# A change to a kernel

A Trainium2 kernel in Tile for eight cores. Each change is traced through the code before it is run; then its result is given, and at the end why.

## The inputs

From the reference program:

~~~python
D_MODEL = 1024
BATCH = 1
SEQ = 2048
DEPTH = 1
DN_HEADS = 4
DN_HEAD_DIM = 128
DN_WIDTH = DN_HEADS * DN_HEAD_DIM
CONV_WIDTH = 4
CHUNK = 64
SWA_Q_HEADS = 8
SWA_KV_HEADS = 2
SWA_HEAD_DIM = 64
SWA_GROUP = SWA_Q_HEADS // SWA_KV_HEADS
SWA_WIDTH = SWA_Q_HEADS * SWA_HEAD_DIM
SWA_KV_WIDTH = SWA_KV_HEADS * SWA_HEAD_DIM
WINDOW = 128
ROPE_THETA = 500000.0
ROPE_DIM = SWA_HEAD_DIM // 4
N_BRANCH = 2
BRANCH_WIDTH = DN_WIDTH
DEEPNORM_ALPHA = (2.0 * DEPTH) ** 0.25
DEEPNORM_BETA = (8.0 * DEPTH) ** -0.25
LN_EPS = 1e-5
NORM_EPS = 1e-6
IN_SIZES = (DN_WIDTH, DN_WIDTH, DN_WIDTH,
            DN_WIDTH,
            DN_HEADS, DN_HEADS,
            SWA_WIDTH, SWA_KV_WIDTH, SWA_KV_WIDTH,
            SWA_WIDTH,
            D_MODEL, D_MODEL)
IN_COLS = sum(IN_SIZES)
IN_OFFSETS = tuple(int(o) for o in np.cumsum(IN_SIZES)[:-1])
kernel_name = "hybrid_gdn_swa_sink_deepnorm"
_drawn_inputs = setup_float32
def setup_float32(seed: int = 0) -> dict:
    key = jax.random.key(0)
    ks = jax.random.split(key, 11)
    x = jax.random.normal(ks[0], (BATCH, SEQ, D_MODEL), jnp.float32)
    seg_scale = (1.0, 1.0, DEEPNORM_BETA, 1.0, 1.0, 1.0, 1.0, 1.0, DEEPNORM_BETA, 1.0, 1.0, 1.0)
    col_scale = np.concatenate([np.full((n,), sc, np.float32) for n, sc in zip(IN_SIZES, seg_scale)])
    w_in = (jax.random.normal(ks[1], (DEPTH, D_MODEL, IN_COLS), jnp.float32)
            * (D_MODEL ** -0.5) * jnp.asarray(col_scale, jnp.float32))
    conv_w = jax.random.normal(ks[2], (DEPTH, CONV_WIDTH, 3 * DN_WIDTH), jnp.float32) * (CONV_WIDTH ** -0.5)
    a_log = jnp.log(jax.random.uniform(ks[3], (DEPTH, DN_HEADS), jnp.float32, minval=1.0, maxval=16.0))
    dt = jnp.exp(jax.random.uniform(ks[4], (DEPTH, DN_HEADS), jnp.float32,
                                    minval=float(np.log(1e-3)), maxval=float(np.log(1e-1))))
    dt_bias = dt + jnp.log(-jnp.expm1(-dt))
    dn_norm_w = 1.0 + 0.02 * jax.random.normal(ks[5], (DEPTH, DN_HEAD_DIM), jnp.float32)
    sinks = 0.5 * jax.random.normal(ks[6], (DEPTH, SWA_Q_HEADS), jnp.float32)
    w_branch = (jax.random.normal(ks[7], (DEPTH, N_BRANCH, BRANCH_WIDTH, D_MODEL), jnp.float32)
                * (BRANCH_WIDTH ** -0.5) * DEEPNORM_BETA)
    w_out = jax.random.normal(ks[8], (DEPTH, D_MODEL, D_MODEL), jnp.float32) * (D_MODEL ** -0.5) * DEEPNORM_BETA
    ln_g = 1.0 + 0.02 * jax.random.normal(ks[9], (DEPTH, D_MODEL), jnp.float32)
    ln_b = 0.02 * jax.random.normal(ks[10], (DEPTH, D_MODEL), jnp.float32)
    return {"x": x, "w_in": w_in, "conv_w": conv_w, "a_log": a_log, "dt_bias": dt_bias,
            "dn_norm_w": dn_norm_w, "sinks": sinks, "w_branch": w_branch, "w_out": w_out,
            "ln_g": ln_g, "ln_b": ln_b}
def setup_float32(seed=0):
    import zlib
    import numpy as np
    out = dict(_drawn_inputs(seed))
    spreads = {}
    factors = {'dt_bias': 2.81, 'dn_norm_w': 33.106, 'sinks': 64.0, 'ln_g': 8.12, 'ln_b': 8.323}
    for name, (base, spread) in spreads.items():
        noise = np.random.default_rng([zlib.crc32(name.encode()), seed]).standard_normal(out[name].shape)
        drawn = base * np.exp(spread * noise) if base else spread * noise
        out[name] = jnp.asarray(drawn.astype(out[name].dtype))
    for name, factor in factors.items():
        out[name] = (out[name] * factor).astype(out[name].dtype)
    return out
def setup_inputs():
    return {k: jnp.asarray(v).astype(jnp.bfloat16) for k, v in setup_float32(0).items()}
~~~

## The kernel

This version passes the check below.

~~~python
import numpy as np
import ml_dtypes
from concourse import bass, mybir
from concourse.replica_groups import get_cc_xor_peer_info
BF = mybir.dt.bfloat16
F32 = mybir.dt.float32
I32 = mybir.dt.int32
ACTF = mybir.ActivationFunctionType
ALU = mybir.AluOpType
AX = mybir.AxisListType
NEG = -1.0e30
ALPHA = 2.0 ** 0.25
GROUPS = [list(range(8))]
SEQ = 2048
LEVELS = [1, 2, 4, 8, 16, 32, 64]
CQ, CK, CV, CZ, CB, CSQ, CSK, CSZ, CGA, CGB = 0, 512, 1024, 1536, 2048, 2056, 2568, 2824, 3336, 4360
def input_shard_spec():
    return {}
def _bf(a):
    return np.ascontiguousarray(np.asarray(a, np.float32).astype(ml_dtypes.bfloat16))
def _consts():
    j = np.arange(128)[:, None]
    i = np.arange(128)[None, :]
    blocks = []
    for s in LEVELS:
        m = (i // (2 * s) == j // (2 * s)) & ((i // s) % 2 == 1) & ((j // s) % 2 == 0)
        blocks.append(np.where(m if s == 1 else m.T, -1.0, 0.0))
    blocks.append(np.where(i >= j, 0.0, NEG))
    prev = np.where(i > j, 0.0, NEG)
    own = np.where(i <= j, 0.0, NEG)
    blocks += [prev, own]
    cb = _bf(np.concatenate(blocks, axis=1))
    tri = np.where(j <= i, 1.0, 0.0).astype(np.float32)
    mask0 = np.stack([np.concatenate([np.full((128, 128), NEG) if c == 0 else prev, own], axis=1) for c in range(8)])
    inv = np.float32(500000.0) ** (-np.arange(0, 16, 2, dtype=np.float32) / np.float32(16))
    ang = np.arange(SEQ, dtype=np.float32)[:, None] * inv[None, :]
    cs = np.concatenate([np.cos(ang), np.cos(ang), np.sin(ang), np.sin(ang)], axis=1).astype(np.float32)
    per = np.zeros((8, 128, 96), np.float32)
    flag = np.ones((8, 128, 1), np.float32)
    flag[0] = 0.0
    for c in range(8):
        for t in range(3):
            r0 = (c * 256 - 128 + t * 128) % SEQ
            per[c, :, t * 32:(t + 1) * 32] = cs[r0:r0 + 128]
    return _bf(np.eye(128)), cb, tri, _bf(mask0.reshape(8 * 128, 256)), per.reshape(8 * 128, 96), flag.reshape(8 * 128, 1)
def build(tc, ins, outs, tap=None):
    nc = tc.nc
    out = outs[0]
    V, S, G, T = nc.vector, nc.scalar, nc.gpsimd, nc.tensor
    pid = nc.partition_id()
    id_np, cb_np, tri_np, mask0_np, per_np, flag_np = _consts()
    id_d = nc.inline_tensor(id_np, name="k_id")
    cb_d = nc.inline_tensor(cb_np, name="k_cb")
    sel_np = np.zeros((24, 8, 128), np.float32)
    for i in range(24):
        sel_np[i, i % 8, :] = 1.0
    sel_d = nc.inline_tensor(_bf(sel_np), name="k_sel")
    tri_d = nc.inline_tensor(tri_np, name="k_tri")
    m0_d = nc.inline_tensor(mask0_np, name="k_m0")
    per_d = nc.inline_tensor(per_np, name="k_per")
    flag_d = nc.inline_tensor(flag_np, name="k_flag")
    x = ins["x"][0]
    w_in = ins["w_in"][0].rearrange("(k p) c -> p k c", p=128)
    wo_d = ins["w_out"][0]
    with (
        tc.sbuf_pool(name="main", bufs=1) as P,
        tc.sbuf_pool(name="wts", bufs=1) as W,
        tc.sbuf_pool(name="zone", bufs=1) as Z,
        tc.sbuf_pool(name="rot", bufs=2) as R,
        tc.psum_pool(name="psj", bufs=2) as PJ,
        tc.psum_pool(name="psg", bufs=3) as PG,
        tc.psum_pool(name="pst", bufs=1) as PT,
        tc.psum_pool(name="psa", bufs=2) as PA,
    ):
        def sb(shape, dt, name):
            return P.tile(shape, dt, name=name, tag=name)
        def zt(shape, dt, name, off):
            return Z.tile(shape, dt, name=name, tag=name, offset=off)
        def rot(shape, dt, tag):
            return R.tile(shape, dt, name=tag, tag=tag, bufs={"f5": 4, "b5": 5, "b10": 4, "hT": 4}.get(tag, 2))
        def pj():
            return PJ.tile([128, 512], F32, name="pj", tag="pj")
        def pg():
            return PG.tile([128, 512], F32, name="pg", tag="pg")
        def pt():
            return PT.tile([128, 1024], BF, name="pt", tag="pt")
        def pgbf():
            return PG.tile([128, 1024], BF, name="pg", tag="pg")
        def pa():
            return PA.tile([128, 512], F32, name="pa", tag="pa")
        def pabf():
            return PA.tile([128, 1024], BF, name="pa", tag="pa")
        def rsqrt(y, a, n):
            G.tensor_tensor(out=y[:], in0=a[:], in1=mhalf[:, 0:n], op=ALU.pow)
        sd, ad_, gd = nc.sync.dma_start, nc.scalar.dma_start, nc.gpsimd.dma_start
        xr = sb([128, 2, 1024], BF, "xr")
        xh = rot([128, 1024], BF, "b10")
        idn = sb([128, 128], BF, "idn")
        wq = W.tile([128, 8, 1536], BF, name="wq", tag="wq", offset=0)
        per = sb([128, 96], F32, "per")
        flag = sb([128, 1], F32, "flag")
        cwr = sb([49, 128], BF, "cwr")
        wba = sb([128, 8, 8], BF, "wba")
        ad = sb([128, 16], BF, "ad")
        tri = sb([128, 128], F32, "tri")
        cb = sb([128, 10 * 128], BF, "cb")
        sel = zt([128, 8, 128], BF, "sel", 8192)
        G.memset(sel[:].rearrange("p a b -> p (a b)"), 0.0)
        m0 = sb([128, 256], BF, "m0")
        ad_(out=idn[:], in_=id_d[:])
        for t in range(2):
            sd(out=xr[:, t, :], in_=x[bass.ds(pid * 256 + t * 128, 128), :])
        sd(out=xh[:], in_=x[bass.ds((pid * 256 + (SEQ - 128)) % SEQ, 128), :])
        sd(out=wq[:, :, 512:768], in_=w_in[:, :, 512:768])
        sd(out=wba[:], in_=w_in[:, :, CB:CB + 8])
        sd(out=per[:], in_=per_d[bass.ds(pid * 128, 128), :])
        ad_(out=cwr[0:48, :], in_=ins["conv_w"][0].rearrange("k (t p) -> (k t) p", p=128))
        ad_(out=cwr[48:49, :], in_=ins["dn_norm_w"][:])
        gd(out=flag[:], in_=flag_d[bass.ds(pid * 128, 128), :])
        gd(out=ad[:, 0:4], in_=ins["a_log"][:].to_broadcast([128, 4]))
        gd(out=ad[:, 4:8], in_=ins["dt_bias"][:].to_broadcast([128, 4]))
        gd(out=tri[:], in_=tri_d[:])
        sd(out=wq[:, :, 768:1024], in_=w_in[:, :, 768:1024])
        gd(out=sel[0:24], in_=sel_d[:])
        gd(out=ad[:, 8:16], in_=ins["sinks"][:].to_broadcast([128, 8]))
        gd(out=m0[:], in_=m0_d[bass.ds(pid * 128, 128), :])
        sd(out=cb[:], in_=cb_d[:])
        for a, b in [(1024, 1536), (0, 512)]:
            sd(out=wq[:, :, a:b], in_=w_in[:, :, a:b])
        ws = W.tile([128, 8, 1280], BF, name="ws", tag="ws", offset=24576)
        sd(out=ws[:, :, 512:768], in_=w_in[:, :, CSK:CSK + 256])
        sd(out=ws[:, :, 0:512], in_=w_in[:, :, CSQ:CSQ + 512])
        sd(out=ws[:, :, 768:1280], in_=w_in[:, :, CSZ:CSZ + 512])
        wz = W.tile([128, 8, 512], BF, name="wz", tag="wz", offset=45056)
        sd(out=wz[:], in_=w_in[:, :, CZ:CZ + 512])
        wga = W.tile([128, 8, 1024], BF, name="wga", tag="wga", offset=0)
        wgb = W.tile([128, 8, 1024], BF, name="wgb", tag="wgb", offset=53248)
        sd(out=wgb[:], in_=w_in[:, :, CGB:CGB + 1024])
        sd(out=wga[:], in_=w_in[:, :, CGA:CGA + 1024])
        wbr = W.tile([128, 8, 1024], BF, name="wbr", tag="wbr", offset=16384)
        sd(out=wbr[:], in_=ins["w_branch"][0].rearrange("n (k p) d -> p (n k) d", p=128))
        wo = W.tile([128, 8, 1024], BF, name="wo", tag="wo", offset=32768)
        sd(out=wo[:], in_=wo_d.rearrange("(k p) d -> p k d", p=128))
        ident = idn[:]
        lmask = [cb[:, 128 * i:128 * (1 + i)] for i in range(7)]
        dmask = cb[:, 896:1024]
        smask = cb[:, 1024:1280]
        order = tc.manual_schedule(engines={mybir.EngineType.PE})
        order.__enter__()
        ones_b = sb([128, 1], BF, "ones_b")
        V.memset(ones_b[:], 1.0)
        ones_f = sb([128, 128], F32, "ones_f")
        V.memset(ones_f[:], 1.0)
        mhalf = sb([128, 16], F32, "mhalf")
        V.memset(mhalf[:], -0.5)
        wm = zt([128, 512], BF, "wm", 10240)
        V.memset(wm[:], 0.0)
        pw = pj()
        for _ in range(6):
            T.matmul(pw[:], lhsT=wm[:, 0:128], rhs=wm[:], start=True, stop=True)
        adf = sb([128, 16], F32, "adf")
        G.tensor_copy(out=adf[:, 0:8], in_=ad[:, 0:8])
        PN = []
        for c in range(2):
            Pn = zt([128, 6, 4, 128], BF, f"P{c}", 30720 + 6144 * c)
            G.memset(Pn[:].rearrange("p a h d -> p (a h d)"), 0.0)
            PN.append(Pn)
        kTz = sb([128, 2, 2, 384], BF, "kTz")
        G.memset(kTz[:].rearrange("p a b c -> p (a b c)"), 0.0)
        vx = sb([128, 3, 2, 65], BF, "vx")
        G.memset(vx[:].rearrange("p a b c -> p (a b c)"), 1.0)
        sp = sb([128, 16, 8], BF, "sp")
        G.memset(sp[:].rearrange("p a b -> p (a b)"), 0.0)
        xT = sb([128, 8, 384], BF, "xT")
        def xpose(t):
            p = (pgbf, pt, pabf)[t]()
            for k in range(8):
                T.transpose(out=p[:, k * 128:(k + 1) * 128], in_=(xh[:, k * 128:(k + 1) * 128] if t == 0 else xr[:, t - 1, k * 128:(k + 1) * 128]), identity=ident)
            src = p[:].rearrange("p (k r) -> p k r", k=8)
            dst = xT[:, :, t * 128:(t + 1) * 128]
            if t == 0:
                V.tensor_scalar_mul(out=dst, in0=src, scalar1=flag[:])
            elif t == 2:
                V.tensor_copy(out=dst, in_=src)
            else:
                S.copy(out=dst, in_=src)
        xpose(1)
        xpose(2)
        xpose(0)
        cw = sb([128, 49], F32, "cw")
        dnw = sb([128, 1], F32, "dnw")
        def conv_weights():
            pcw = pabf()
            T.transpose(out=pcw[:, 0:49], in_=cwr[:], identity=ident[0:49, 0:49])
            V.tensor_copy(out=cw[:], in_=pcw[:, 0:49])
            V.tensor_scalar_mul(out=dnw[:], in0=cw[:, 48:49], scalar1=0.25 / ALPHA)
        dg = zt([128, 8, 4, 128], BF, "dg", 0)
        def diag(t):
            for k in range(4):
                w1 = cw[:, k * 12 + t:k * 12 + t + 1]
                if k < 3 or t in (4, 5, 6, 7):
                    V.tensor_scalar_mul(out=dg[:, t - 4, k, :], in0=ident, scalar1=w1)
                else:
                    S.activation(out=dg[:, t - 4, k, :], in_=ident, func=ACTF.Copy, scale=w1)
        qkv = zt([128, 12, 256], BF, "qkv", 12288)
        torder = [4, 5, 6, 7, 8, 9, 10, 11, 0, 1, 2, 3]
        hts, pcs = {}, {}
        def proj(n):
            t = torder[n]
            ph = pj()
            for k in range(8):
                T.matmul(ph[:, 0:259], lhsT=wq[:, k, t * 128:(t + 1) * 128], rhs=xT[:, k, 125:384], start=(k == 0), stop=(k == 7))
            hts[n] = rot([128, 259], BF, "hT")
            (V.tensor_copy if n < 4 else S.copy)(out=hts[n][:], in_=ph[:, 0:259])
            if 0 < n < 8:
                diag(t)
        def conv(n):
            t, m = torder[n], n % 2
            if m == 0:
                pcs[n // 2] = pa() if n < 8 else rot([128, 512], F32, "f5")
            pc = pcs[n // 2]
            ms = slice(m * 256, (m + 1) * 256)
            if n < 8:
                for k in range(4):
                    T.matmul(pc[:, ms], lhsT=dg[:, t - 4, k, :], rhs=hts[n][:, k:k + 256], start=(k == 0), stop=(k == 3))
            else:
                V.tensor_scalar_mul(out=pc[:, ms], in0=hts[n][:, 0:256], scalar1=cw[:, t:t + 1])
                for k in range(1, 4):
                    V.scalar_tensor_tensor(out=pc[:, ms], in0=hts[n][:, k:k + 256], scalar=cw[:, k * 12 + t:k * 12 + t + 1], in1=pc[:, ms], op0=ALU.mult, op1=ALU.add)
            if m == 1:
                th = rot([128, 512], F32, "f5")
                S.activation(out=th[:], in_=pc[:], func=ACTF.Tanh, scale=0.5)
                V.scalar_tensor_tensor(out=qkv[:, t - 1:t + 1, :].rearrange("p t r -> p (t r)"), in0=th[:], scalar=1.0, in1=pc[:], op0=ALU.add, op1=ALU.mult)
        sinkf = adf[:, 8:16]
        beta = sb([128, 2, 4], F32, "beta")
        g = sb([128, 2, 4], F32, "g")
        g8 = g[:].rearrange("p t h -> p (t h)")
        b8 = beta[:].rearrange("p t h -> p (t h)")
        ee = sb([128, 3, 8], F32, "ee")
        ngc = sb([128, 8], F32, "ngc")
        eg, egl, el = ee[:, 0, :], ee[:, 1, :], ee[:, 2, :]
        decT = []
        gc = sb([128, 16], F32, "gc")
        def ba():
            pba = pg()
            for t in range(2):
                for k in range(8):
                    T.matmul(pba[:, t * 8:t * 8 + 8], lhsT=xT[:, k, (t + 1) * 128:(t + 2) * 128], rhs=wba[:, k, :], start=(k == 0), stop=(k == 7))
            pbv = pba[:, 0:16].rearrange("p (t c) -> p t c", t=2)
            u = sb([128, 2, 4], F32, "u")
            V.tensor_tensor(out=u[:], in0=pbv[:, :, 4:8], in1=adf[:, 4:8].unsqueeze(1).to_broadcast([128, 2, 4]), op=ALU.add)
            ua = sb([128, 2, 4], F32, "ua")
            S.activation(out=ua[:], in_=u[:], func=ACTF.Abs)
            S.activation(out=ua[:], in_=ua[:], func=ACTF.Exp, scale=-1.0)
            S.activation(out=beta[:], in_=pbv[:, :, 0:4], func=ACTF.Exp, scale=-1.0)
            ea = sb([128, 4], F32, "ea")
            S.activation(out=ea[:], in_=adf[:, 0:4], func=ACTF.Exp)
            S.activation(out=ua[:], in_=ua[:], func=ACTF.Ln, bias=1.0)
            V.scalar_tensor_tensor(out=ua[:], in0=u[:], scalar=0.0, in1=ua[:], op0=ALU.max, op1=ALU.add)
            V.scalar_tensor_tensor(out=g[:], in0=ua[:], scalar=-1.0, in1=ea[:].unsqueeze(1).to_broadcast([128, 2, 4]), op0=ALU.mult, op1=ALU.mult)
            V.tensor_scalar_add(out=beta[:], in0=beta[:], scalar1=1.0)
            V.reciprocal(out=beta[:], in_=beta[:])
        def cums():
            pgc = pg()
            T.matmul(pgc[:, 0:8], lhsT=tri[:], rhs=g8, start=True, stop=True)
            T.matmul(pgc[:, 8:16], lhsT=ones_f[:], rhs=g8, start=True, stop=True)
            V.tensor_copy(out=gc[:], in_=pgc[:, 0:16])
            V.tensor_scalar_mul(out=ngc[:], in0=gc[:, 0:8], scalar1=-1.0)
            V.tensor_sub(out=ee[:, 2, :], in0=gc[:, 8:16], in1=gc[:, 0:8])
            V.tensor_copy(out=ee[:, 0:2, :], in_=gc[:].rearrange("p (a b) -> p a b", a=2))
            S.activation(out=ee[:], in_=ee[:], func=ACTF.Exp)
        gT = sb([128, 128], BF, "gT")
        def gsplit():
            r1 = sb([128, 8], F32, "r1")
            V.tensor_copy(out=sp[:, 0, :], in_=gc[:, 0:8])
            V.tensor_sub(out=r1[:], in0=gc[:, 0:8], in1=sp[:, 0, :])
            V.tensor_copy(out=sp[:, 1, :], in_=r1[:])
            V.tensor_sub(out=r1[:], in0=r1[:], in1=sp[:, 1, :])
            V.tensor_copy(out=sp[:, 2, :], in_=r1[:])
        def gtrans():
            p = pgbf()
            T.transpose(out=p[:, 0:128], in_=sp[:].rearrange("p a b -> p (a b)"), identity=ident)
            V.tensor_copy(out=gT[:], in_=p[:, 0:128])
        def decay(c):
            pr = pg()
            for h in range(4):
                T.matmul(pr[:, h * 128:(h + 1) * 128], lhsT=ident, rhs=dmask, start=True, stop=False)
                T.matmul(pr[:, h * 128:(h + 1) * 128], lhsT=sel[:, c * 4 + h, :], rhs=gT[:], start=False, stop=True)
            d = zt([128, 4, 128], F32, f"decT{c}", 22528 + 2048 * c)
            for h in range(4):
                S.activation(out=d[:, h, :], in_=pr[:, h * 128:(h + 1) * 128], func=ACTF.Exp, bias=ngc[:, c * 4 + h:c * 4 + h + 1])
            decT.append(d)
        sq = zt([128, 8, 256], BF, "sq", 18432)
        rn = [sb([128, 8], F32, "rnk"), sb([128, 8], F32, "rnq")]
        sc = sb([128, 6, 8], F32, "sc")
        rk = rn[0][:]
        def norms(typ):
            off = (4, 0)[typ]
            V.tensor_tensor(out=sq[:, off:off + 4, :], in0=qkv[:, off:off + 4, :], in1=qkv[:, off:off + 4, :], op=ALU.mult)
        def norms_b(typ):
            off = (4, 0)[typ]
            pss = pg()
            for c in range(2):
                for h in range(4):
                    T.matmul(pss[:, c * 4 + h:c * 4 + h + 1], lhsT=sq[:, off + h, c * 128:(c + 1) * 128], rhs=ones_b[:], start=True, stop=True)
            xn = sb([128, 8], F32, f"xn{typ}")
            V.tensor_scalar_add(out=xn[:], in0=pss[:, 0:8], scalar1=4.0e-6)
            rsqrt(rn[typ], xn, 8)
            if typ == 0:
                V.tensor_tensor(out=sc[:, 0, :], in0=rk, in1=b8, op=ALU.mult)
                V.scalar_tensor_tensor(out=sc[:, 1, :], in0=sc[:, 0, :], scalar=-1.0, in1=eg, op0=ALU.mult, op1=ALU.mult)
                V.tensor_tensor(out=sc[:, 2, :], in0=rk, in1=el, op=ALU.mult)
                V.tensor_scalar_mul(out=sc[:, 5, :], in0=b8, scalar1=0.5)
        def norms_c():
            V.tensor_scalar_mul(out=sc[:, 3, :], in0=rn[1][:], scalar1=128.0 ** -0.5)
            V.tensor_tensor(out=sc[:, 4, :], in0=sc[:, 3, :], in1=eg, op=ALU.mult)
        krow, kt, qd, vk, LI, kqT = [None] * 2, [None] * 2, [None] * 2, [None] * 2, [None] * 2, [None] * 2
        for c in range(2):
            LI[c] = sb([128, 4, 2, 128], BF, f"LI{c}")
            kqT[c] = zt([128, 2, 4, 128], BF, f"kq{c}", 26624 + 2048 * c)
            kt[c] = sb([128, 4, 128], BF, f"kt{c}")
            qd[c] = sb([128, 4, 128], BF, f"qd{c}")
            vk[c] = sb([128, 4, 256], BF, f"vk{c}")
            krow[c] = sb([128, 4, 128], BF, f"kr{c}")
        def rows_of(off, c, p=None):
            p = p or pt()
            for h in range(4):
                T.transpose(out=p[:, h * 128:(h + 1) * 128], in_=qkv[:, off + h, c * 128:(c + 1) * 128], identity=ident)
            return p
        def krows():
            p = pt()
            for c in range(2):
                for h in range(4):
                    T.transpose(out=p[:, c * 512 + h * 128:c * 512 + (h + 1) * 128], in_=qkv[:, 4 + h, c * 128:(c + 1) * 128], identity=ident)
            for c in range(2):
                S.copy(out=krow[c][:].rearrange("p h d -> p (h d)"), in_=p[:, c * 512:(c + 1) * 512])
        kbs = {}
        def scale_rows(c, m, rows, j):
            kb = rot([128, 4, 128], BF, "b5")
            for h in range(4):
                V.tensor_scalar_mul(out=kb[:, h, :], in0=rows[:, h, :], scalar1=sc[:, j, c * 4 + h:c * 4 + h + 1])
            kbs[c, m] = kb
        def scaled_T(c, m):
            p = pgbf()
            for h in range(4):
                T.transpose(out=p[:, h * 128:(h + 1) * 128], in_=kbs[c, m][:, h, :], identity=ident)
            (V.tensor_copy if m == 0 else S.copy)(out=kqT[c][:, m].rearrange("p h d -> p (h d)"), in_=p[:, 0:512])
        def gram(c, m):
            p = pg()
            for h in range(4):
                T.matmul(p[:, h * 128:(h + 1) * 128], lhsT=qkv[:, 4 + h, c * 128:(c + 1) * 128], rhs=kqT[c][:, m, h, :], start=True, stop=True)
            for h in range(4):
                V.scalar_tensor_tensor(out=LI[c][:, h, m, :], in0=p[:, h * 128:(h + 1) * 128], scalar=rk[:, c * 4 + h:c * 4 + h + 1], in1=decT[c][:, h, :], op0=ALU.mult, op1=ALU.mult)
        def per_row(j, c):
            return sc[:, j, c * 4:c * 4 + 4].unsqueeze(2).to_broadcast([128, 4, 128])
        def vrows(c):
            p = rows_of(8, c)
            r = rot([128, 4, 128], BF, "b5")
            S.copy(out=r[:].rearrange("p h d -> p (h d)"), in_=p[:, 0:512])
            G.tensor_tensor(out=vk[c][:, :, 0:128], in0=r[:], in1=per_row(5, c), op=ALU.mult)
        def kscaled(c):
            G.tensor_tensor(out=vk[c][:, :, 128:256], in0=krow[c][:], in1=per_row(1, c), op=ALU.mult)
        def ktail(c):
            G.tensor_tensor(out=kt[c][:], in0=krow[c][:], in1=per_row(2, c), op=ALU.mult)
        def qrows(c):
            p = rows_of(0, c)
            r = rot([128, 4, 128], BF, "b5")
            S.copy(out=r[:].rearrange("p h d -> p (h d)"), in_=p[:, 0:512])
            for h in range(4):
                V.tensor_scalar_mul(out=qd[c][:, h, :], in0=r[:, h, :], scalar1=sc[:, 4, c * 4 + h:c * 4 + h + 1])
            scale_rows(c, 1, r, 3)
        XT, TT = [None] * 2, [None] * 2
        def inv_x(c):
            X = sb([128, 4, 128], BF, f"X{c}")
            V.tensor_tensor(out=X[:], in0=LI[c][:, :, 0, :], in1=lmask[0].unsqueeze(1).to_broadcast([128, 4, 128]), op=ALU.mult)
            V.tensor_tensor(out=X[:], in0=X[:], in1=ident.unsqueeze(1).to_broadcast([128, 4, 128]), op=ALU.add)
            XT[c] = X
        def inv_t(c):
            Tm = sb([128, 4, 128], BF, f"T{c}")
            p = pgbf()
            for h in range(4):
                T.transpose(out=p[:, h * 128:(h + 1) * 128], in_=XT[c][:, h, :], identity=ident)
            S.copy(out=Tm[:].rearrange("p h d -> p (h d)"), in_=p[:, 0:512])
            TT[c] = Tm
        def half(ap, s, which):
            return ap.rearrange("p h (b two s) -> p h b two s", two=2, s=s)[:, :, :, which, :]
        def packed(ap, s):
            return ap.rearrange("p (h b s) -> p h b s", h=4, s=s)
        def inv_a(c, l):
            s = LEVELS[l]
            X, Tm, Pl = XT[c], TT[c], PN[c][:, l - 1]
            p1 = pg()
            for h in range(4):
                T.matmul(p1[:, h * 64:(h + 1) * 64].rearrange("p (b s) -> p b s", s=s), lhsT=LI[c][:, h, 0, :], rhs=half(Tm[:], s, 0)[:, h], start=True, stop=True)
            mk = lmask[l].rearrange("p (b two s) -> p b two s", two=2, s=s)[:, :, 0, :]
            V.tensor_tensor(out=half(Pl, s, 0), in0=packed(p1[:, 0:256], s), in1=mk.unsqueeze(1).to_broadcast([128, 4, 64 // s, s]), op=ALU.mult)
        def inv_b(c, l):
            s = LEVELS[l]
            X, Tm, Pl = XT[c], TT[c], PN[c][:, l - 1]
            p = pg()
            for h in range(4):
                T.matmul(p[:, 256 + h * 64:256 + (h + 1) * 64].rearrange("p (b s) -> p b s", s=s), lhsT=Pl[:, h, :], rhs=half(X[:], s, 1)[:, h], start=True, stop=True)
            if l < 6:
                for h in range(4):
                    o = p[:, h * 64:(h + 1) * 64].rearrange("p (b s) -> p b s", s=s)
                    T.matmul(o, lhsT=X[:, h, :], rhs=half(Pl, s, 0)[:, h], start=True, stop=False)
                    T.matmul(o, lhsT=ident, rhs=half(Tm[:], s, 0)[:, h], start=False, stop=True)
                S.copy(out=half(Tm[:], s, 0), in_=packed(p[:, 0:256], s))
            V.tensor_tensor(out=half(X[:], s, 1), in0=packed(p[:, 256:512], s), in1=half(X[:], s, 1), op=ALU.add)
        UW = [sb([128, 4, 256], BF, f"UW{c}") for c in range(2)]
        def uw_(c):
            for hp in range(2):
                p = pg()
                for m in range(2):
                    h = hp * 2 + m
                    T.matmul(p[:, m * 256:(m + 1) * 256], lhsT=XT[c][:, h, :], rhs=vk[c][:, h, :], start=True, stop=True)
                (S.copy if hp == 0 else V.tensor_copy)(out=UW[c][:, hp * 2:hp * 2 + 2, :].rearrange("p h d -> p (h d)"), in_=p[:])
        B1 = sb([128, 4, 128], BF, "B1")
        A1 = sb([128, 4, 128], BF, "A1")
        A2T = sb([128, 4, 128], BF, "A2T")
        snd = sb([128, 2, 4, 128], BF, "snd")
        def trans1():
            for hp in range(2):
                p = pg()
                for m in range(2):
                    h = hp * 2 + m
                    T.matmul(p[:, m * 256:(m + 1) * 256], lhsT=kt[0][:, h, :], rhs=UW[0][:, h, :], start=True, stop=True)
                pv = p[:].rearrange("p (m a d) -> p m a d", m=2, a=2)
                S.copy(out=B1[:, hp * 2:hp * 2 + 2, :], in_=pv[:, :, 0, :])
                for m in range(2):
                    h = hp * 2 + m
                    V.scalar_tensor_tensor(out=A1[:, h, :], in0=ident, scalar=egl[:, h:h + 1], in1=pv[:, m, 1, :], op0=ALU.mult, op1=ALU.add)
        def trans2():
            p = pg()
            for h in range(4):
                T.matmul(p[:, h * 128:(h + 1) * 128], lhsT=UW[1][:, h, 128:256], rhs=kt[1][:, h, :], start=True, stop=True)
            for h in range(4):
                V.scalar_tensor_tensor(out=A2T[:, h, :], in0=ident, scalar=egl[:, 4 + h:5 + h], in1=p[:, h * 128:(h + 1) * 128], op0=ALU.mult, op1=ALU.add)
        def compose():
            p = pg()
            for h in range(4):
                T.matmul(p[:, h * 128:(h + 1) * 128], lhsT=A2T[:, h, :], rhs=B1[:, h, :], start=True, stop=False)
                T.matmul(p[:, h * 128:(h + 1) * 128], lhsT=kt[1][:, h, :], rhs=UW[1][:, h, 0:128], start=False, stop=True)
            S.copy(out=snd[:, 1].rearrange("p h d -> p (h d)"), in_=p[:])
            p = pg()
            for h in range(4):
                T.matmul(p[:, h * 128:(h + 1) * 128], lhsT=A1[:, h, :], rhs=A2T[:, h, :], start=True, stop=True)
            V.tensor_copy(out=snd[:, 0].rearrange("p h d -> p (h d)"), in_=p[:])
        RT, OL = [None] * 2, [None] * 2
        def local_out(c):
            p = pg()
            for h in range(4):
                T.matmul(p[:, h * 128:(h + 1) * 128], lhsT=UW[c][:, h, 128:256], rhs=LI[c][:, h, 1, :], start=True, stop=False)
                T.matmul(p[:, h * 128:(h + 1) * 128], lhsT=qd[c][:, h, :], rhs=ident, start=False, stop=True)
            r = sb([128, 4, 128], BF, f"RT{c}")
            S.copy(out=r[:].rearrange("p h d -> p (h d)"), in_=p[:])
            RT[c] = r
        def local_out2(c):
            r = RT[c]
            p = pg()
            for h in range(4):
                T.matmul(p[:, h * 128:(h + 1) * 128], lhsT=LI[c][:, h, 1, :], rhs=UW[c][:, h, 0:128], start=True, stop=(c == 0))
                if c == 1:
                    T.matmul(p[:, h * 128:(h + 1) * 128], lhsT=r[:, h, :], rhs=B1[:, h, :], start=False, stop=True)
            o = zt([128, 512], BF, f"OL{c}", 18432 + 1024 * c)
            S.copy(out=o[:], in_=p[:])
            OL[c] = o
            if c == 1:
                p = pg()
                for h in range(4):
                    T.matmul(p[:, h * 128:(h + 1) * 128], lhsT=A1[:, h, :], rhs=r[:, h, :], start=True, stop=True)
                r2 = sb([128, 4, 128], BF, "RT2")
                V.tensor_copy(out=r2[:].rearrange("p h d -> p (h d)"), in_=p[:])
                RT[c] = r2
        szb = [sb([128, 8, 64], BF, f"szb{b}") for b in range(2)]
        sza = [sb([128, 512], BF, f"sza{b}") for b in range(2)]
        yb = sb([128, 2, 512], BF, "yb")
        qT = sb([128, 4, 256], BF, "qT")
        ybT = sb([128, 4, 256], BF, "ybT")
        def rope(dst, src, t, n):
            cc_ = per[:, t * 32:t * 32 + 16].unsqueeze(1).to_broadcast([128, n, 16])
            ss_ = per[:, t * 32 + 16:t * 32 + 32].unsqueeze(1).to_broadcast([128, n, 16])
            a = rot([128, n, 16], F32, f"ra{n}")
            b = rot([128, n, 16], F32, f"rb{n}")
            V.tensor_tensor(out=a[:], in0=src, in1=cc_, op=ALU.mult)
            V.tensor_tensor(out=b[:], in0=src, in1=ss_, op=ALU.mult)
            G.tensor_tensor(out=dst[:, :, 0:8], in0=a[:, :, 0:8], in1=b[:, :, 8:16], op=ALU.subtract)
            G.tensor_tensor(out=dst[:, :, 8:16], in0=a[:, :, 8:16], in1=b[:, :, 0:8], op=ALU.add)
        dps, turn = {}, [0]
        def dense(key, w, a, b, t, part):
            if part == 0:
                dps[key] = (pj, pa)[turn[0] % 2]()
                turn[0] += 1
            p = dps[key]
            for k in range(part * 4, part * 4 + 4):
                T.matmul(p[:, 0:b - a], lhsT=xT[:, k, t * 128:(t + 1) * 128], rhs=w[:, k, a:b], start=(k == 0), stop=(k == 7))
            return p
        krs, qrs = {}, {}
        def kv_a(t):
            dense(("k", t), ws, 512, 768, t, 0)
            p = dense(("k", t), ws, 512, 768, t, 1)
            kr = rot([128, 2, 2, 64], BF, "kr")
            S.copy(out=kr[:, :, 0, :], in_=p[:, 0:128].rearrange("p (g d) -> p g d", g=2))
            S.copy(out=vx[:, t, :, 0:64], in_=p[:, 128:256].rearrange("p (g d) -> p g d", g=2))
            rope(kr[:, :, 0, :], p[:, 0:128].rearrange("p (g d) -> p g d", g=2)[:, :, 0:16], t, 2)
            G.tensor_copy(out=kr[:, :, 1, :], in_=kr[:, :, 0, :])
            krs[t] = kr
        def kv_b(t):
            pp = pabf()
            for gg in range(2):
                T.transpose(out=pp[:, gg * 128:(gg + 1) * 128], in_=krs[t][:, gg].rearrange("p a d -> p (a d)"), identity=ident)
            for hf in range(2):
                (V.tensor_copy if hf else S.copy)(out=kTz[hf * 64:(hf + 1) * 64, :, hf, t * 128:(t + 1) * 128], in_=pp[hf * 64:(hf + 1) * 64, 0:256].rearrange("p (g r) -> p g r", g=2))
        def q_a(b, part):
            p = dense(("q", b), ws, 0, 512, b + 1, part)
            if part == 0:
                return
            qr = rot([128, 8, 64], BF, "b5")
            S.copy(out=qr[:].rearrange("p h d -> p (h d)"), in_=p[:])
            rope(qr[:], p[:].rearrange("p (h d) -> p h d", h=8)[:, :, 0:16], b + 1, 8)
            qrs[b] = qr
        def q_b(b):
            pp = pabf()
            for j in range(4):
                T.transpose(out=pp[:, j * 128:(j + 1) * 128], in_=qrs[b][:, 2 * j:2 * j + 2, :].rearrange("p h d -> p (h d)"), identity=ident)
            S.copy(out=qT[:, :, b * 128:(b + 1) * 128], in_=pp[:, 0:512].rearrange("p (j r) -> p j r", j=4))
        def zgate(w, a, b, dst, part):
            p = dense((a, b), w, a, a + 512, b + 1, part)
            if part == 0:
                return
            th = rot([128, 512], F32, "f5")
            S.activation(out=th[:], in_=p[:], func=ACTF.Tanh, scale=0.5)
            V.scalar_tensor_tensor(out=dst, in0=th[:], scalar=1.0, in1=p[:], op0=ALU.add, op1=ALU.mult)
        at = {}
        def att_a(b, gg):
            mk = m0[:] if b == 0 else smask
            mx = rot([128, 4], F32, "mx")
            pr = rot([128, 4, 256], BF, "b10")
            nm = rot([128, 4], F32, "nm")
            es = rot([128, 4], F32, "es")
            sms = []
            for j2 in range(2):
                p = pa()
                for hf in range(2):
                    T.matmul(p[:, hf * 256:(hf + 1) * 256], lhsT=qT[:, gg * 2 + j2, b * 128:(b + 1) * 128], rhs=kTz[:, gg, hf, b * 128:b * 128 + 256], start=True, stop=True)
                sm = rot([128, 2, 256], F32, "f5")
                sms.append(sm)
                for hf in range(2):
                    h = j2 * 2 + hf
                    V.tensor_tensor_reduce(out=sm[:, hf, :], in0=p[:, hf * 256:(hf + 1) * 256], in1=mk, scale=0.125, scalar=sinkf[:, gg * 4 + h:gg * 4 + h + 1], op0=ALU.add, op1=ALU.max, accum_out=mx[:, h:h + 1])
            V.tensor_scalar_mul(out=nm[:], in0=mx[:], scalar1=-1.0)
            for h in range(4):
                S.activation(out=pr[:, h, :], in_=sms[h // 2][:, h % 2, :], func=ACTF.Exp, bias=nm[:, h:h + 1])
            V.tensor_tensor(out=es[:], in0=nm[:], in1=sinkf[:, gg * 4:gg * 4 + 4], op=ALU.add)
            S.activation(out=es[:], in_=es[:], func=ACTF.Exp)
            at[b, gg] = pr, es
        def att_b(b, gg):
            pr, es = at[b, gg]
            pp = pt()
            for h in range(4):
                for kb_ in range(2):
                    i = h * 2 + kb_
                    T.transpose(out=pp[:, i * 128:(i + 1) * 128], in_=pr[:, h, kb_ * 128:(kb_ + 1) * 128], identity=ident)
            pT = rot([128, 8, 128], BF, "b10")
            V.tensor_copy(out=pT[:].rearrange("p a q -> p (a q)"), in_=pp[:])
            at[b, gg] = pT, es
        def att_c(b, gg):
            pT, es = at[b, gg]
            py = pg()
            for h in range(4):
                for kb_ in range(2):
                    T.matmul(py[:, h * 65:(h + 1) * 65], lhsT=pT[:, h * 2 + kb_, :], rhs=vx[:, b + kb_, gg, :], start=(kb_ == 0), stop=(kb_ == 1))
            pyv = py[:, 0:260].rearrange("p (h d) -> p h d", h=4)
            den = rot([128, 4], F32, "den")
            V.tensor_tensor(out=den[:], in0=pyv[:, :, 64], in1=es[:], op=ALU.add)
            V.reciprocal(out=den[:], in_=den[:])
            for h in range(4):
                H = gg * 4 + h
                V.scalar_tensor_tensor(out=yb[:, b, H * 64:(H + 1) * 64], in0=pyv[:, h, 0:64], scalar=den[:, h:h + 1], in1=szb[b][:, H, :], op0=ALU.mult, op1=ALU.mult)
        def att_t(b):
            pp = pt()
            for j in range(4):
                T.transpose(out=pp[:, j * 128:(j + 1) * 128], in_=yb[:, b, j * 128:(j + 1) * 128], identity=ident)
            S.activation(out=ybT[:, :, b * 128:(b + 1) * 128], in_=pp[:, 0:512].rearrange("p (j r) -> p j r", j=4), func=ACTF.Copy, scale=0.25 / ALPHA)
        gth = zt([128, 2, 8, 2, 128], BF, "gth", 0)
        gps = {}
        def gate(d, t):
            p = gps[d // 2, t] = pj() if d % 2 == 0 else gps[d // 2, t]
            for br in range(2):
                o = (d % 2) * 256 + br * 128
                for k in range(8):
                    T.matmul(p[:, o:o + 128], lhsT=(wga, wgb)[br][:, k, d * 128:(d + 1) * 128], rhs=xT[:, k, (t + 1) * 128:(t + 2) * 128], start=(k == 0), stop=(k == 7))
            if d % 2 == 1:
                S.activation(out=gth[:, t, d - 1:d + 1].rearrange("p a b r -> p (a b r)"), in_=p[:], func=ACTF.Tanh, scale=0.5)
        fillers = []
        def fill(n=1):
            for _ in range(n):
                if fillers:
                    fillers.pop(0)()
        def pc(n):
            def f():
                if n < 12:
                    proj(n)
                conv(n - 1)
            return f
        conv_weights()
        proj(0)
        ba()
        diag(4)
        proj(1)
        conv(0)
        proj(2)
        conv(1)
        cums()
        proj(3)
        gsplit()
        conv(2)
        proj(4)
        conv(3)
        gtrans()
        G.tensor_copy(out=adf[:, 8:16], in_=ad[:, 8:16])
        decay(0)
        norms(0)
        decay(1)
        proj(5)
        conv(4)
        norms_b(0)
        krows()
        zb = szb[0][:].rearrange("p h d -> p (h d)"), szb[1][:].rearrange("p h d -> p (h d)")
        gorder = [(d, t) for t in range(2) for d in range(8)]
        def G_(n=1):
            for _ in range(n):
                gate(*gorder.pop(0))
        qa = [lambda b=b, part=part: q_a(b, part) for b in range(2) for part in range(2)]
        fillers += [pc(6), pc(7), pc(8), lambda: (vrows(0), kv_a(1)), lambda: (vrows(1), pc(9)()), lambda: kv_a(0), pc(10), lambda: kv_a(2), pc(11),
                    qa[0], qa[1], pc(12), qa[2], lambda: (norms(1), qa[3]())]
        zs = [lambda b=b, part=part: zgate(ws, 768, b, zb[b], part) for b in range(2) for part in range(2)]
        fillers += [zs[0], zs[1], lambda: norms_b(1), zs[2], zs[3]]
        fillers += [lambda b=b, part=part: zgate(wz, 0, b, sza[b][:], part) for b in range(2) for part in range(2)]
        fill()
        for c in range(2):
            scale_rows(c, 0, krow[c], 0)
        kscaled(0)
        kscaled(1)
        fill()
        scaled_T(0, 0)
        scaled_T(1, 0)
        fill()
        gram(0, 0)
        inv_x(0)
        gram(1, 0)
        inv_x(1)
        fill(2)
        inv_t(0)
        fill()
        inv_t(1)
        fill()
        ktail(0)
        ktail(1)
        for l in range(1, 7):
            inv_a(0, l)
            inv_a(1, l)
            fill()
            inv_b(0, l)
            inv_b(1, l)
            fill()
        uw_(0)
        uw_(1)
        fill()
        kv_b(1)
        trans2()
        trans1()
        fill()
        kv_b(0)
        norms_c()
        qrows(0)
        compose()
        qrows(1)
        fill(len(fillers))
        al = zt([128, 8, 2, 4, 128], BF, "al", 30720)
        with tc.collective(replica_groups=GROUPS, shared_outs=[al[:]], sems=1) as cc:
            (rs,) = cc.sems
            inc = cc.remote_dma_broadcast_einops(
                al[:].rearrange("p r a h d -> p r (a h d)"), snd[:].rearrange("p a h d -> p (a h d)"), remote_sem=rs, repeat="R p f -> S p R f")
            cc.wait_inc(rs, inc, acquire=[al[:]])
        q_b(0)
        scaled_T(0, 1)
        kv_b(2)
        G_()
        q_b(1)
        scaled_T(1, 1)
        gram(0, 1)
        att_a(0, 0)
        G_()
        gram(1, 1)
        G_()
        local_out(0)
        att_a(0, 1)
        local_out(1)
        G_()
        Sall = zt([128, 8, 512], BF, "Sall", 22528)
        G.memset(Sall[:, 0, :], 0.0)
        G.tensor_copy(out=Sall[:, 1, :], in_=al[:, 0, 1].rearrange("p h d -> p (h d)"))
        lng = zt([128, 2, 1024], BF, "lng", 8192)
        sd(out=lng[:, 0, :], in_=ins["ln_g"][:].to_broadcast([128, 1024]))
        sd(out=lng[:, 1, :], in_=ins["ln_b"][:].to_broadcast([128, 1024]))
        def chain(r):
            p = pg()
            for h in range(4):
                T.matmul(p[:, h * 128:(h + 1) * 128], lhsT=al[:, r, 0, h, :], rhs=Sall[:, r, h * 128:(h + 1) * 128], start=True, stop=True)
            V.tensor_tensor(out=Sall[:, r + 1, :], in0=p[:], in1=al[:, r, 1].rearrange("p h d -> p (h d)"), op=ALU.add)
        att_b(0, 0)
        local_out2(0)
        G_()
        att_c(0, 0)
        local_out2(1)
        chain(1)
        att_b(0, 1)
        G_()
        att_a(1, 0)
        chain(2)
        att_c(0, 1)
        G_()
        chain(3)
        att_a(1, 1)
        att_t(0)
        G_()
        chain(4)
        att_b(1, 0)
        G_()
        chain(5)
        att_c(1, 0)
        att_b(1, 1)
        G_()
        chain(6)
        G_()
        att_c(1, 1)
        Sin = W.tile([128, 512], BF, name="Sin", tag="Sin", offset=51200)
        V.tensor_copy(out=Sin[:], in_=Sall[:, bass.ds(pid, 1), :].rearrange("p a d -> p (a d)"))
        yaT = W.tile([128, 4, 256], BF, name="yaT", tag="yaT", offset=49152)
        yas, os_ = [None] * 2, [None] * 2
        def o_a(c):
            p = pg()
            for h in range(4):
                T.matmul(p[:, h * 128:(h + 1) * 128], lhsT=RT[c][:, h, :], rhs=Sin[:, h * 128:(h + 1) * 128], start=True, stop=False)
                T.matmul(p[:, h * 128:(h + 1) * 128], lhsT=ident, rhs=OL[c][:, h * 128:(h + 1) * 128], start=False, stop=True)
            osq = rot([128, 128], F32, "osq")
            so = rot([128, 4], F32, "so")
            for h in range(4):
                S.activation(out=osq[:], in_=p[:, h * 128:(h + 1) * 128], func=ACTF.Square, accum_out=so[:, h:h + 1])
            V.tensor_scalar(out=so[:], in0=so[:], scalar1=1.0 / 128, scalar2=1.0e-6, op0=ALU.mult, op1=ALU.add)
            rs4 = rot([128, 4], F32, "rs4")
            rsqrt(rs4, so, 4)
            os_[c] = p, rs4
        def o_c(c):
            p, rs4 = os_[c]
            ya = rot([128, 512], BF, "b5")
            for h in range(4):
                hs = slice(h * 128, (h + 1) * 128)
                V.scalar_tensor_tensor(out=ya[:, hs], in0=p[:, hs], scalar=rs4[:, h:h + 1], in1=sza[c][:, hs], op0=ALU.mult, op1=ALU.mult)
            yas[c] = ya
        def o_b(c):
            pp = pt()
            for h in range(4):
                T.transpose(out=pp[:, h * 128:(h + 1) * 128], in_=yas[c][:, h * 128:(h + 1) * 128], identity=ident)
            S.activation(out=yaT[:, :, c * 128:(c + 1) * 128], in_=pp[:, 0:512].rearrange("p (j r) -> p j r", j=4), func=ACTF.Copy, scale=dnw[:])
        o_a(0)
        G_()
        o_a(1)
        G_()
        att_t(1)
        o_c(0)
        G_()
        o_b(0)
        o_c(1)
        yo = zt([128, 2, 1024], BF, "yo", 47104)
        gat = [zt([128, 7, 1024], BF, "gat0", 30720)]
        gat += [W.tile([128, 7, n], BF, name=f"gat{t}", tag=f"gat{t}", offset=o) for t, n, o in ((1, 256, 53248), (2, 256, 56832), (3, 512, 60416))]
        ov = out[0].rearrange("(r t p) d -> p r t d", t=2, p=128)
        eps = sb([128, 1], F32, "eps")
        G.memset(eps[:], 1.0e-5 / (ALPHA * ALPHA))
        mTs, pos = {}, {}
        def branch(t, d2):
            ts_ = slice(t * 128, (t + 1) * 128)
            if d2 == 0:
                mTs[t] = zt([128, 8, 128], BF, f"mT{t}", 12288 + 2048 * t)
            mT = mTs[t]
            p = (pj, pg)[d2 % 2]()
            for dd in range(2):
                d = d2 * 2 + dd
                for br, yT in ((1, ybT), (0, yaT)):
                    for k in range(4):
                        T.matmul(p[:, dd * 256 + br * 128:dd * 256 + (br + 1) * 128], lhsT=wbr[:, br * 4 + k, d * 128:(d + 1) * 128], rhs=yT[:, k, ts_], start=(k == 0), stop=(k == 3))
            mg = rot([128, 2, 2, 128], BF, "b5")
            V.scalar_tensor_tensor(out=mg[:].rearrange("p a b r -> p (a b) r"), in0=gth[:, t, d2 * 2:d2 * 2 + 2].rearrange("p a b r -> p (a b) r"), scalar=1.0,
                                   in1=p[:].rearrange("p (a r) -> p a r", a=4), op0=ALU.add, op1=ALU.mult)
            V.tensor_tensor(out=mT[:, d2 * 2:d2 * 2 + 2, :], in0=mg[:, :, 0, :], in1=mg[:, :, 1, :], op=ALU.add)
        def resid(t):
            pos[t] = []
            for n in range(2):
                p = pa()
                if t == 0:
                    T.matmul(p[:], lhsT=ident, rhs=xr[:, t, n * 512:(n + 1) * 512], start=True, stop=False)
                pos[t].append(p)
        def outp(t):
            w = (512, 256)[t]
            ng = 1024 // w
            st = rot([128, ng, 6], F32, f"st{t}")
            po = [pos[t][n * w // 512][:, n * w % 512:n * w % 512 + w] for n in range(ng)]
            for n in (range(ng) if t == 0 else (0, 2, 1, 3)):
                if t == 1:
                    T.matmul(po[n], lhsT=ident, rhs=xr[:, t, n * w:(n + 1) * w], start=True, stop=False)
                for k in range(8):
                    T.matmul(po[n], lhsT=mTs[t][:, k, :], rhs=wo[:, k, n * w:(n + 1) * w], start=False, stop=(k == 7))
                V.bn_stats(out=st[:, n, :], in_=po[n])
            mv = rot([128, 2], F32, "mv")
            V.bn_aggr(out=mv[:], in_=st[:].rearrange("p a b -> p (a b)"))
            rs_ = rot([128, 1], F32, "rs")
            if t == 0:
                ve = rot([128, 1], F32, "ve")
                V.tensor_scalar_add(out=ve[:], in0=mv[:, 1:2], scalar1=1.0e-5 / (ALPHA * ALPHA))
                rsqrt(rs_, ve, 1)
            else:
                S.activation(out=rs_[:], in_=mv[:, 1:2], func=ACTF.Sqrt, bias=eps[:])
                V.reciprocal(out=rs_[:], in_=rs_[:])
            nb = rot([128, 1], F32, "nb")
            V.scalar_tensor_tensor(out=nb[:], in0=mv[:, 0:1], scalar=-1.0, in1=rs_[:], op0=ALU.mult, op1=ALU.mult)
            yn = rot([128, 1024], BF, "b10")
            for n in range(ng):
                ns = slice(n * w, (n + 1) * w)
                S.activation(out=yn[:, ns], in_=po[n], func=ACTF.Identity, scale=rs_[:], bias=nb[:])
                V.tensor_tensor(out=yn[:, ns], in0=yn[:, ns], in1=lng[:, 0, ns], op=ALU.mult)
                V.tensor_tensor(out=yo[:, t, ns], in0=yn[:, ns], in1=lng[:, 1, ns], op=ALU.add)
        def gather(t, pieces):
            tiles = [gat[i] for i, a, b in pieces]
            with tc.collective(replica_groups=GROUPS, shared_outs=[g_[:] for g_ in tiles], sems=len(tiles), stream=f"g{t}") as cc:
                for arm in tc.SwitchCoreId([mybir.EngineType.Pool], n=128):
                    r = arm.logical % 8
                    cc.wait_entry_barrier(synchronizes=[g_[:] for g_ in tiles])
                    if r == 0:
                        n = 0
                        for q in range(1, 8):
                            pi = get_cc_xor_peer_info(arm.logical ^ q, q, node_id_4=arm.node_id_4)
                            n += bin(pi.peer_dma_mask).count("1")
                        for g_, sem in zip(tiles, cc.sems):
                            cc.wait_inc(sem, n, acquire=[g_[:]])
                    else:
                        pi = get_cc_xor_peer_info(arm.logical, r, node_id_4=arm.node_id_4)
                        for (i, a, b), sem in zip(pieces, cc.sems):
                            cc.remote_dma(gat[i][:, r - 1, :], yo[:, t, a:b], remote_sem=sem, pid=pi.peer_pid, routing_id=pi.peer_routing_id, dma_engine_mask=pi.peer_dma_mask)
            for i, a, b in pieces:
                nc.sync.dma_start(out=ov[:, 1:8, t, a:b], in_=gat[i][:], cond=(pid == 0))
        if tap:
            tap(nc, locals())
        dmy = sb([128, 1], F32, "dmy")
        resid(0)
        for d2 in range(4):
            branch(0, d2)
            if d2 == 1:
                o_b(1)
        outp(0)
        G_(len(gorder))
        S.activation(out=dmy[:], in_=gth[:, 1, 7, 0, 0:1], func=ACTF.Sqrt, scale=0.0, bias=eps[:])
        for d2 in range(4):
            branch(1, d2)
        resid(1)
        outp(1)
        order.__exit__(None, None, None)
        for t in range(2):
            nc.sync.dma_start(out=ov[:, 0, t, :], in_=yo[:, t, :], cond=(pid == 0))
            gather(t, [[(0, 0, 1024)], [(1, 0, 256), (2, 256, 512), (3, 512, 1024)]][t])
def kernel(tc, ins, outs):
    build(tc, ins, outs)
~~~

## The check

Each version is built for the chip and then run in the instruction-level simulator with its race detector on. The run must end, and the outputs must be finite and agree with the reference within bounds. A version can fail by a data race, a semaphore race, a deadlock, NaN or inf, wrong values, a read of memory that it has not written, or a refusal by the build. The simulator fills memory that was never written with NaN and refuses most reads of bytes that still belong to an earlier tile. Tile gives a tile its slot at its first write; tiles of one tag take their slots in the order in which the code first writes them, while other ready work may be reordered; a deadlock over slots is found when the kernel is built. The race detector takes semaphore waits and drains, with what follows from them, as order. Queue order serves between TensorE's matmuls and transposes, except in the row-tile case below; on another engine it does not order a compute instruction's write after an earlier compute instruction's read, whatever the distance. It also counts as data races, when nothing orders them, two engines on one PSUM bank and 32-partition quadrant, reads included; two matmuls from different row tiles of one tiling mode into one bank and quadrant; and two Pool instructions in which different Q7 cores both read or both write the same 16 partitions, the cores being counted from each operand's start partition. A wait on an engine's compute instruction covers its earlier compute instructions. Most reads of SBUF or PSUM bytes last written under another tensor's name are refused, padding included.

## Change 1, to the kernel above

~~~diff
--- before.py
+++ after.py
@@ -224,9 +224,10 @@
                 for k in range(4):
                     T.matmul(pc[:, ms], lhsT=dg[:, t - 4, k, :], rhs=hts[n][:, k:k + 256], start=(k == 0), stop=(k == 3))
             else:
-                V.tensor_scalar_mul(out=pc[:, ms], in0=hts[n][:, 0:256], scalar1=cw[:, t:t + 1])
+                E = G if n in (9, 11) else V
+                E.tensor_scalar_mul(out=pc[:, ms], in0=hts[n][:, 0:256], scalar1=cw[:, t:t + 1])
                 for k in range(1, 4):
-                    V.scalar_tensor_tensor(out=pc[:, ms], in0=hts[n][:, k:k + 256], scalar=cw[:, k * 12 + t:k * 12 + t + 1], in1=pc[:, ms], op0=ALU.mult, op1=ALU.add)
+                    E.scalar_tensor_tensor(out=pc[:, ms], in0=hts[n][:, k:k + 256], scalar=cw[:, k * 12 + t:k * 12 + t + 1], in1=pc[:, ms], op0=ALU.mult, op1=ALU.add)
             if m == 1:
                 th = rot([128, 512], F32, "f5")
                 S.activation(out=th[:], in_=pc[:], func=ACTF.Tanh, scale=0.5)
@@ -650,9 +651,8 @@
         inv_x(0)
         gram(1, 0)
         inv_x(1)
-        fill(2)
+        fill(3)
         inv_t(0)
-        fill()
         inv_t(1)
         fill()
         ktail(0)
@@ -695,8 +695,8 @@
         gram(1, 1)
         G_()
         local_out(0)
+        local_out(1)
         att_a(0, 1)
-        local_out(1)
         G_()
         Sall = zt([128, 8, 512], BF, "Sall", 22528)
         G.memset(Sall[:, 0, :], 0.0)
@@ -807,12 +807,20 @@
             ng = 1024 // w
             st = rot([128, ng, 6], F32, f"st{t}")
             po = [pos[t][n * w // 512][:, n * w % 512:n * w % 512 + w] for n in range(ng)]
-            for n in (range(ng) if t == 0 else (0, 2, 1, 3)):
-                if t == 1:
+            def part(n, ks):
+                if t == 1 and ks[0] == 0:
                     T.matmul(po[n], lhsT=ident, rhs=xr[:, t, n * w:(n + 1) * w], start=True, stop=False)
-                for k in range(8):
+                for k in ks:
                     T.matmul(po[n], lhsT=mTs[t][:, k, :], rhs=wo[:, k, n * w:(n + 1) * w], start=False, stop=(k == 7))
-                V.bn_stats(out=st[:, n, :], in_=po[n])
+                if ks[-1] == 7:
+                    V.bn_stats(out=st[:, n, :], in_=po[n])
+            first = (0, 1) if t == 0 else (0, 2)
+            for ks in (range(6), range(6, 8)):
+                for n in first:
+                    part(n, ks)
+            for n in range(ng):
+                if n not in first:
+                    part(n, range(8))
             mv = rot([128, 2], F32, "mv")
             V.bn_aggr(out=mv[:], in_=st[:].rearrange("p a b -> p (a b)"))
             rs_ = rot([128, 1], F32, "rs")
@@ -828,7 +836,10 @@
             yn = rot([128, 1024], BF, "b10")
             for n in range(ng):
                 ns = slice(n * w, (n + 1) * w)
-                S.activation(out=yn[:, ns], in_=po[n], func=ACTF.Identity, scale=rs_[:], bias=nb[:])
+                if t == 1 and n == 0:
+                    V.tensor_scalar(out=yn[:, ns], in0=po[n], scalar1=mv[:, 0:1], scalar2=rs_[:], op0=ALU.subtract, op1=ALU.mult)
+                else:
+                    S.activation(out=yn[:, ns], in_=po[n], func=ACTF.Identity, scale=rs_[:], bias=nb[:])
                 V.tensor_tensor(out=yn[:, ns], in0=yn[:, ns], in1=lng[:, 0, ns], op=ALU.mult)
                 V.tensor_tensor(out=yo[:, t, ns], in0=yn[:, ns], in1=lng[:, 1, ns], op=ALU.add)
         def gather(t, pieces):
~~~

### Trace

1. Hunks in order.
 - `conv(n)`, n = 9 and 11: `E = G`, so one `tensor_scalar_mul` and three `scalar_tensor_tensor` go to Pool. Touches `pc` (tag `f5`, SBUF F32, columns 256:512), `hts[n]` (tag `hT`, bf16) and `cw`.
 - `fill(3)` before `inv_t(0)`, and the `fill()` between the two `inv_t` removed. Touches PE order and tags `pa`, `pg`, `kr`.
 - `local_out(1)` before `att_a(0, 1)`. Touches tags `pg`, `pa`, `RT1`.
 - `outp`: matmuls split into k = 0..5 and k = 6..7 over `first`. Touches tag `pa` banks, start/stop flags and `st`.
 - `outp(1)`, n = 0: `V.tensor_scalar` from PSUM replaces the ScalarE Identity. Touches `po[0]`, `mv`, `rs_`, `yn`.

2. Is any Pool operand in PSUM? `pcs[n // 2] = pa() if n < 8 else rot([128, 512], F32, "f5")`: for n = 9, `pcs[4]` was made at n = 8 by `rot`; for n = 11, `pcs[5]` at n = 10. Both are SBUF. `hts` and `cw` are SBUF too, `cw` being F32 [128, 49] sliced to [128, 1]. The Trainium skill bars GpSimd from PSUM, and nothing here is in PSUM. It lists copies, memsets and two-input tensor ops for this engine and does not say whether the scalar-tensor-tensor form is refused there. Shapes are [128, 256] for all three tensors, so only that acceptance stays unproved.

3. Are the Pool accesses ordered and correct? At n = 9, ms = 256:512. The first instruction writes pc from taps `hts[:, 0:256]`, then k = 1, 2, 3 add taps 1:257, 2:258, 3:259; the hT tile has 259 columns. The scalar indices for t = 1 are 1, 13, 25, 37; for n = 11, t = 3: 3, 15, 27, 39, the same as before. Each in-place update reads and writes identical elements. Every operand starts at partition 0, so core k works on 16k..16k+15 in all four instructions and no two cores share partitions. The RAW and WAW chain, and the wait of `S.activation(out=th[:], in_=pc[:]...)` on both the Vector half and the Pool half, follow from accesses to the same tile, which Tile tracks with semaphores. No stale read results.

4. Do `f5` or `hT` slots tangle? The first write of `pcs[4]` remains the Vector one at n = 8, and of `pcs[5]` at n = 10. The `f5` order is th2, th3, pcs4, th4, pcs5, th5, then the zgate tiles, unchanged over 4 slots. `hts[9]` takes the slot of `hts[5]`, read by conv(5) on PE before. The Pool chain waits for the hT copy on ScalarE and `cw`; neither waits for Pool's chain. No cycle closes.

5. The filler move. Consumption: pc(6); pc(7); pc(8); then `fill(3)` takes `(vrows(0), kv_a(1))`, `(vrows(1), pc(9))`, `kv_a(0)`; after both `inv_t`, `fill()` takes pc(10). Formerly `kv_a(0)` sat between the `inv_t` calls. The total popped is the same, so everything from `ktail` on is unchanged. Can `kv_a(0)` need something produced by `inv_t(0)`? It reads `xT` and `ws`, and takes a `pa` slot (turn 1). The preceding `pa` users are `pcs[2]` and `pcs[3]`, whose conv(7) ran in pc(8); their readers are the Tanh and its Vector companion. `inv_t` is not among them. `kr` is the second of two slots. The `pg` sequence gram(0,0), gram(1,0), inv_t(0), inv_t(1) is untouched, since `kv_a` uses pj/pa and `vrows` uses pt. With three `pg` slots, inv_t(1) reuses gram(0,0)'s, freed by the Vector writes of `LI[0]` that `inv_x(0)` itself needs. No loop.

6. `local_out(1)` earlier. It reads `UW[1]`, `LI[1][:, h, 1, :]`, `qd[1]` and `ident`. `gram(1, 1)` writes that part of `LI[1]` and stands above it; `qd[1]` comes from `qrows(1)` and `UW[1]` from `uw_(1)`. It takes one `pg` slot after gram(1,1) and local_out(0), the same tag order as before, because `att_a` takes `pa` only. `RT1` is a single tile. Nothing is read before its writer.

7. Split accumulation, t = 0: w = 512, ng = 2, `first = (0, 1)`. `resid(0)` issued `start=True` into two separate `pa` tiles, each one bank. Calls are part(0, 0..5), part(1, 0..5), part(0, 6..7), part(1, 6..7); stop at k = 7 and bn_stats only when `ks[-1] == 7`. All 8 k are done once per bank, and the final loop does nothing.

8. t = 1: w = 256, ng = 4, so n = 0, 1 share bank X and n = 2, 3 share bank Y. The question is whether a `start=True` lands in a bank with an open group, which the Trainium skill says would clear the first group's bits over the whole bank. `first = (0, 2)` starts one group in X and one in Y, interleaved but in different banks; both close at k = 7. Only then do n = 1 and n = 3 start, as `range(8)` has `ks[0] == 0`. For `range(6, 8)` `ks[0]` is 6, so no second start. Clearing X's bits at n = 1 leaves n = 0's data intact. The bn_stats reads of n = 0 against n = 1's writes are a Vector/TensorE pair in one tile, which Tile serializes by bank. First writes run `pos[1][0]`, then `pos[1][1]`, as created. The suspicion fails on bank numbers.

9. The Vector normalization. `(po - mean) * rs` equals `po * rs + nb`, since `nb = mean * -1 * rs`. Both pointer scalars are F32 [128, 1], satisfying the shared-dtype rule; there is one PSUM tensor input and the output is bf16 in SBUF. `nb` still serves n = 1..3.

10. Does it collide? Vector reads `po[0]` while ScalarE may read `po[1]` for n = 1, both in bank X. The Trainium skill counts a ScalarE read with a VectorE read as a collision. Both views are of one tile, `pos[1][0]`, and Tile's bank tracker serializes any same-bank pair of two engines within a tensor, reads included. `kv_a` has the same form: `S.copy` of `p[:, 0:128]` beside Vector `rope` reads of `p`. Serialized, at the cost of some time.

11. `yn` columns 0:256 are written by Vector, then multiplied and added by Vector, with Tile's waits between. `yo` is complete before the stores and `gather`, whose lines are unchanged.

12. Weighing. No certain fault appears. The riskiest new access is the Vector read of `po[0]` beside ScalarE's of `po[1]`, closed by both being slices of `pos[1][0]` under bank tracking. The remaining doubt is the builder's acceptance of `E.scalar_tensor_tensor` on Pool. The forecast is a pass, with a build refusal as the next most likely result.

Verdict before the run: it passes the check (chance of passing: 80 in 100).

### Result

The version was refused by the build.

~~~text
ValueError: I-704: Engine Pool is invalid for TensorScalarPtr instruction. Must be DVE. A scalar_tensor_tensor runs only on the Vector engine (DVE), and the compiler refuses the program. Use nc.vector.scalar_tensor_tensor
~~~

## Trying a fix

Step 2 of the trace left open exactly this: whether Pool accepts the scalar-tensor-tensor form. I-704 answers that a TensorScalarPtr instruction from `scalar_tensor_tensor` must be on DVE. The line is `E.scalar_tensor_tensor` with `E = G` at n = 9 and 11; the taps need Pool's two-input form instead.

~~~diff
--- before.py
+++ after.py
@@ -224,11 +224,17 @@
                 for k in range(4):
                     T.matmul(pc[:, ms], lhsT=dg[:, t - 4, k, :], rhs=hts[n][:, k:k + 256], start=(k == 0), stop=(k == 3))
+            elif m == 1:
+                th = rot([128, 512], F32, "f5")
+                G.tensor_tensor(out=pc[:, ms], in0=hts[n][:, 0:256], in1=cw[:, t:t + 1].to_broadcast([128, 256]), op=ALU.mult)
+                for k in range(1, 4):
+                    G.tensor_tensor(out=th[:, 0:256], in0=hts[n][:, k:k + 256], in1=cw[:, k * 12 + t:k * 12 + t + 1].to_broadcast([128, 256]), op=ALU.mult)
+                    G.tensor_tensor(out=pc[:, ms], in0=pc[:, ms], in1=th[:, 0:256], op=ALU.add)
             else:
-                E = G if n in (9, 11) else V
-                E.tensor_scalar_mul(out=pc[:, ms], in0=hts[n][:, 0:256], scalar1=cw[:, t:t + 1])
+                V.tensor_scalar_mul(out=pc[:, ms], in0=hts[n][:, 0:256], scalar1=cw[:, t:t + 1])
                 for k in range(1, 4):
-                    E.scalar_tensor_tensor(out=pc[:, ms], in0=hts[n][:, k:k + 256], scalar=cw[:, k * 12 + t:k * 12 + t + 1], in1=pc[:, ms], op0=ALU.mult, op1=ALU.add)
+                    V.scalar_tensor_tensor(out=pc[:, ms], in0=hts[n][:, k:k + 256], scalar=cw[:, k * 12 + t:k * 12 + t + 1], in1=pc[:, ms], op0=ALU.mult, op1=ALU.add)
             if m == 1:
-                th = rot([128, 512], F32, "f5")
+                if n < 8:
+                    th = rot([128, 512], F32, "f5")
                 S.activation(out=th[:], in_=pc[:], func=ACTF.Tanh, scale=0.5)
                 V.scalar_tensor_tensor(out=qkv[:, t - 1:t + 1, :].rearrange("p t r -> p (t r)"), in0=th[:], scalar=1.0, in1=pc[:], op0=ALU.add, op1=ALU.mult)
~~~

Pool now issues only `tensor_tensor`, the form that `kscaled` already uses with a broadcast operand. Each product of k = 1, 2, 3 rests in `th[:, 0:256]` before Tanh overwrites it, so no space is added and the `f5` first-write order stays `pcs[4]`, `th`, `pcs[5]`, `th`. All operands start at partition 0. The new risk is the wait chain through `th`, which Tile tracks; a fault hidden in the filler move or the split output sums weighs more, though none is apparent. Chance of passing: 86 in 100.

The patched version passed the check.

The run confirms that the build accepts `G.tensor_tensor` with a broadcast tap and that all hunks pass together; none was tested alone, and the patched version was not run on a chip. The patch cures the fault, keeping both Pool halves at seven instructions each instead of four and taking `th` earlier. "Pool now issues only `tensor_tensor`" holds inside `conv`; elsewhere `G.tensor_copy` and `G.memset` remain.

## Why change 1 failed

The deciding rule is the build's: a `scalar_tensor_tensor` runs on the Vector engine alone, wherever its operands lie. It comes from the message. Before the change every such call, those of `conv(9)` and `conv(11)` included, was written on `V`, and that alone protected these lines. `pc(10)` calls `conv(9)` and `pc(12)` calls `conv(11)`, so both Pool cases are really emitted.

On a chip. The build refuses this version, so no program exists and nothing reaches a chip.

The trace in hindsight. Step 2 reached the right question and left it open: "only that acceptance stays unproved". The verdict then assumed acceptance, and step 12 ranked a build refusal second.

The printed code gave a hint, not proof: in the kernel before the change every `scalar_tensor_tensor` is called on `V`, while `G` computes only with `tensor_tensor`, `tensor_copy` and `memset`. `vrows`, `kscaled` and `ktail` even broadcast per-row scalars through `G.tensor_tensor` with `per_row(...)`, the form that the patched version takes over. An instruction and engine pair with no precedent deserved more weight.

Step 3's tap arithmetic holds, and the patched version uses the same columns. Step 4's `f5` order holds as well: `conv(10)` allocates `pcs[5]` between `th4` and `th5`, and the patched version keeps that order although Pool now makes the first write of `th4` and `th5`. Step 5 is right about `pcs[2]` and `pcs[3]`, since `kv_a(1)`, which comes between, takes `pj` at turn 0.

To carry over. When a change moves an instruction to another engine, check that the engine accepts that instruction form, not only that its operands lie in reachable memory; `scalar_tensor_tensor` is refused on Pool, so an engine variable such as `E = G if ... else V` has to be checked for every call made through it.
